# A change to a kernel

A Trainium2 kernel in raw Bass. Each change is traced through the code before it is run; then its result is given, and at the end why.

## The inputs

From the reference program:

~~~python
D_MODEL = 1024
BATCH = 1
SEQ = 512
DEPTH = 2
N_MIXERS = 2
HEAD_DIM = 128
N_MAIN_HEADS = 12
N_MEM_HEADS = 4
N_MEM = 256
INNER = (N_MAIN_HEADS + N_MEM_HEADS) * HEAD_DIM
MAIN_W = N_MAIN_HEADS * HEAD_DIM
MEM_W = N_MEM_HEADS * HEAD_DIM
RET_KEY_DIM = HEAD_DIM // 2
BLOCK_Q = 128
RET_CHUNK = 128
ROPE_BASE = 10000.0
EPS = 1e-6
NEG = -1e30
FOX_IN = 3 * MAIN_W + N_MAIN_HEADS + MEM_W + INNER
RET_IN = 2 * N_MAIN_HEADS * RET_KEY_DIM + MAIN_W + MEM_W + INNER
N_FOX = len(range(0, DEPTH, N_MIXERS))
N_RET = len(range(1, DEPTH, N_MIXERS))
DEPTH_2 = 1
GRID_W = 64
CTX_LEN = 256
D_HYENA = 512
D_GLA = D_MODEL - D_HYENA
GLA_HEADS = 4
GLA_DK = D_GLA // 2
GLA_DV = D_GLA
GLA_HEAD_DK = GLA_DK // GLA_HEADS
GLA_HEAD_DV = GLA_DV // GLA_HEADS
GATE_RANK = 16
GATE_NORMALIZER = 16.0
GLA_CHUNK = 64
SHORT_CONV = 3
FILTER_EMB = 33
FILTER_BANDS = (FILTER_EMB - 1) // 2
FILTER_HIDDEN = 64
FAST_DECAY_PCT = 0.3
SLOW_DECAY_PCT = 1.5
DECAY_TARGET = 1e-2
D_FF = 4 * D_MODEL
def setup_inputs(seed=0):
    out = dict(first_inputs(seed))
    for name, value in second_inputs(seed + 1).items():
        if name != "x":
            out[name + "_2"] = value
    return out
def setup_inputs(seed=0):
    import zlib
    import numpy as np
    out = dict(_drawn_inputs(seed))
    spreads = {}
    factors = {'mem_norm_g': 8.0,
     'ctx_2': 3.322,
     'c_ctx_2': 4.573,
     'conv_b_2': 4.389,
     'gk_w_fwd_2': 3.048,
     'gk_b_fwd_2': 8.0,
     'gk_w_bwd_2': 4.036,
     'gk_b_bwd_2': 8.0,
     'gla_norm_2': 8.0,
     'norm_mlp_2': 3.795}
    for name, (base, spread) in spreads.items():
        noise = np.random.default_rng([zlib.crc32(name.encode()), seed]).standard_normal(out[name].shape)
        drawn = base * np.exp(spread * noise) if base else spread * noise
        out[name] = __import__('jax').numpy.asarray(drawn.astype(out[name].dtype))
    for name, factor in factors.items():
        out[name] = (out[name] * factor).astype(out[name].dtype)
    return out
~~~

## The kernel

This version passes the check below. Parts that the changes do not touch are left out, as marked.

~~~python
import math
from contextlib import ExitStack
import numpy as np
import concourse.bass as bass
from concourse import mybir
ALU = mybir.AluOpType
ACT = mybir.ActivationFunctionType
AX = mybir.AxisListType
F32 = mybir.dt.float32
F32R = mybir.dt.float32r
BF16 = mybir.dt.bfloat16
U32 = mybir.dt.uint32
# ... lines 13 to 15 left out
T = 512
MAGIC = 12582912.0
# ... lines 18 to 31 left out
class Line:
# ... lines 33 to 42 left out
    def do(self, f, *a, after=(), **k):
        self.wait(*after)
        self.count.n += 1
        self.work.append((f, a, k, self.count.sem, 1))
        return (self.count, self.count.n)
    def dma(self, f, dst, src, count, after=()):
        self.wait(*after)
        count.n += 16
        self.work.append((f, (dst, src), {}, count.sem, 16))
        return (count, count.n)
# ... lines 53 to 66 left out
        self.ap, self.free = ap, ()
# ... lines 68 to 123 left out
def build(nc, a, out, stack):
    V, S, G, PE, SP = nc.vector, nc.scalar, nc.gpsimd, nc.tensor, nc.sync
# ... lines 126 to 130 left out
    def at(name, shape, kb, dt=F32, extra=0):
        return nc.alloc_sbuf_tensor_at(name, shape, dt, offset=BASE + int(kb * KB) + extra)
    pe, dve, act, pool, sp = (Line(count("s_" + n)) for n in ("pe", "dve", "act", "pool", "sp"))
# ... lines 134 to 137 left out
    s_d = [count("s_d%d" % i) for i in range(2)]
    s_c = [count("s_c%d" % i) for i in range(10)]
    s_out = count("s_out")
    psum = stack.enter_context(nc.psum_tensor("banks", [128, 8, 512], F32))
# ... lines 142 to 164 left out
    def P(name, i=0, n=1):
        o = PAR[name][0] + i
        return par[:, o:o + n]
    def copy(dst, src, after=()):
        return act.do(S.activation, dst, src, ACT.Copy, after=after)
    def copy_scaled(dst, src, scale, after=()):
        return act.do(S.activation, dst, src, ACT.Copy, scale=scale, after=after)
    def afn(dst, src, f, after=(), **k):
        return act.do(S.activation, dst, src, f, after=after, **k)
    def tt(dst, x, y, op, after=()):
        return dve.do(V.tensor_tensor, dst, x, y, op, after=after)
# ... lines 176 to 178 left out
        return dve.do(V.tensor_scalar, dst, x, s1, s2, op0, op1, after=after)
    def stt(dst, x, s, y, op0, op1, after=()):
        return dve.do(V.scalar_tensor_tensor, out=dst, in0=x, scalar=s, in1=y, op0=op0, op1=op1, after=after)
    def vcopy(dst, src, after=()):
        return dve.do(V.tensor_copy, dst, src, after=after)
    def mm(dst, w, x, start, stop, after=(), mark=False):
        f = pe.do if mark else pe.quiet
        return f(PE.matmul, dst, w, x, start=start, stop=stop, skip_group_check=True, after=after)
    def tr(dst, x, after=(), mark=False):
        f = pe.do if mark else pe.quiet
        return f(PE.transpose, dst, x, ident[:, :], after=after)
    bank = [Bank(psum[:, i, :]) for i in range(8)]
    lot = [0]
    def halves(t, h_dst, l_dst, after, bias=None):
        return low_half(t, h_dst, l_dst, high_half(t, h_dst, after, bias), after, bias)
    def high_half(t, h_dst, after, bias=None):
        if bias is None:
            return copy(h_dst, t, after=after)
        return afn(h_dst, t, ACT.Identity, bias=bias, after=after)
    def low_half(t, h_dst, l_dst, m, after, bias=None):
# ... lines 199 to 203 left out
        return tt(l_dst, t, h_dst.bitcast(F32), ALU.subtract, after=[m, *after])
# ... lines 205 to 235 left out
    def ada(g, k, s, m):
# ... lines 237 to 239 left out
        for w, c in targets:
            acc = ada_acc[w][:, :]
            if k == 0:
                m2 = ts(acc, raw[:, s, :], c[:, 0:1], None, ALU.mult, after=[m, *silu_c, *ada_free[w]])
            else:
                m2 = stt(acc, raw[:, s, :], c[:, k:k + 1], acc, ALU.mult, ALU.add, after=[m, ada_mark[w]])
# ... lines 246 to 252 left out
    def split_next():
# ... lines 254 to 266 left out
        m1 = copy(wh[:, q, :], raw[:, s, :], after=[m, *w_free[q]])
        m2 = pool.do(G.tensor_tensor, wl[:, q, :], raw[:, s, :], wh[:, q, :].bitcast(F32), ALU.subtract, after=[m1])
        raw_free[s] = [m2]
        ready[u] = m2
# ... lines 271 to 282 left out
    def features(xh, xl, kts, n, first, last, after, banks, slot=None):
        q, m = slot or take()
        w = [wh[:, q, :].rearrange("p (k n) -> p k n", k=4), wl[:, q, :].rearrange("p (k n) -> p k n", k=4)]
        for nt in range(2):
            b = banks[nt]
            for k in range(4):
                wa = w[0][:, k, 128 * nt:128 * nt + 128]
                wb = w[1][:, k, 128 * nt:128 * nt + 128]
# ... lines 291 to 294 left out
                mm(b.ap[:, 0:n], wa, xh[:, kk, 0:n], s0, False, after=af)
                mm(b.ap[:, 0:n], wb, xh[:, kk, 0:n], False, False)
                e = mm(b.ap[:, 0:n], wa, xl[:, kk, 0:n], False, last and k == 3, mark=(k == 3),
                       after=[after[kk]] if halved else ())
            banks[nt].done = e
        if slot is None:
            release(q, e)
    def tokens(xh, xl, nt_tok, kh, after, banks, slot=None):
        q, m = slot or take()
        w = [wh[:, q, :].rearrange("p (k n) -> p k n", k=4), wl[:, q, :].rearrange("p (k n) -> p k n", k=4)]
        for t in range(nt_tok):
            b = banks[t // 2]
            o = b.ap[:, 256 * (t % 2):256 * (t % 2) + 256]
            for k in range(4):
# ... lines 309 to 312 left out
                mm(o, ha, w[0][:, k, :], s0 and t % 2 == 0, False, after=af)
                mm(o, la, w[0][:, k, :], False, False)
                e = mm(o, ha, w[1][:, k, :], False, kh == 1 and k == 3, mark=(k == 3))
# ... lines 316 to 318 left out
        banks = banks or bank[0:2]
# ... lines 320 to 322 left out
        banks = banks or bank[0:2]
# ... lines 324 to 330 left out
    def slot_128(q, m, w, xh, xl, n, after, b):
        for k in range(8):
            mm(b.ap[:, 0:n], w[0][:, k, :], xh[:, k, 0:n], k == 0, False, after=[m, after[k] if after else m, *b.free])
            mm(b.ap[:, 0:n], w[0][:, k, :], xl[:, k, 0:n], False, False)
            e = mm(b.ap[:, 0:n], w[1][:, k, :], xh[:, k, 0:n], False, k == 7, mark=(k == 7))
        b.done = e
        return e
    C0 = 167.5
    T1, T2 = at("T1", [128, T], C0 + 30), at("T2", [128, T], C0 + 32)
    R = at("R", [128, T], C0 + 38)
    ACC = at("ACC", [128, T], C0 + 24)
    ACC2 = at("ACC2", [128, T], C0 + 22)
    one = eps[:, 1:2]
    M = {}
# ... lines 345 to 350 left out
    def add_square(t, n, first, after, acc=None, scale=1.0, name="acc"):
        acc = acc or ACC
        i, q, tf = temp()
        m = afn(q[:, 0:n], t, ACT.Square, after=[*after, *tf], scale=scale)
        if first:
            m = vcopy(acc[:, 0:n], q[:, 0:n], after=[m, *M.get(name + " free", [])])
        else:
            m = tt(acc[:, 0:n], acc[:, 0:n], q[:, 0:n], ALU.add, after=[m, M[name]])
        tfree[i] = [m]
        M[name] = m
    def last_square(t, after):
        i, q, tf = temp()
        M["last"] = i, q, afn(q[:, :], t, ACT.Square, after=[*after, *tf])
    def rstd(src, after, n, dim, dst, dst_free, b):
        last = M.pop("last", None)
        e = mm(b.ap[:, 0:n], ones[:, :], src, True, last is None, after=[*after, *b.free, M["cst"]], mark=True)
        if last:
            i, q, m = last
            e = mm(b.ap[:, 0:n], ones[:, :], q[:, 0:n], False, True, after=[m], mark=True)
            tfree[i] = [e]
        m = afn(dst, b.ap[:, 0:n], ACT.Ln, after=[e, M["eps"], *dst_free], scale=1.0 / dim, bias=eps[:, 0:1])
        b.free = [m]
        return e, afn(dst, dst, ACT.Exp, after=[m], scale=-0.5)
    def acc_rstd(n, free=(), b=bank[6]):
        e, m = rstd(ACC[:, 0:n], [M["acc"]], n, 1024, R[:, 0:n], [*M.get("R free", []), *free], b)
        M["acc free"] = [e]
        return m
    def normed(src, g, rm, n, xh, xl, after, bias=None, ks=range(8), before=None, scale=None):
        scale = scale or R
# ... lines 380 to 386 left out
        for k in ks:
            mb = [before(k)] if before else []
            i, t, tf = temp()
            m = stt(t[:, 0:n], src[:, k, 0:n], g(k), scale[:, 0:n], ALU.mult, ALU.mult, after=[rm, *tf, *after, *mb])
# ... lines 391 to 396 left out
        if low:
            finish_low()
            M["R free"] = [m]
# ... lines 400 to 403 left out
    RM = at("RM", [128, 256], C0 + 8)
    m_par = sp.dma(SP.dma_start, par[:, :], a["par"], s_par)
    load_raw()
    m_mem = [sp.dma(SP.dma_start, MX[:, 4 * i:4 * i + 4, :], a["memT"][:, 4 * i:4 * i + 4, :], s_mem[i])
             for i in range(2)]
    load_raw()
    m_cst = sp.dma(SP.dma_start, ident[:, :], a["cst"][:, 0:128], s_c[0])
    m_cst = sp.dma(SP.dma_start, ones[:, :], a["cst"][:, 128:256], s_c[0])
    m_cst = sp.dma(SP.dma_start, maskf[:, :], a["cst"][:, 256:384], s_c[0])
    M["cst"], M["par"] = m_cst, m_par
    load_raw()
    m_x = sp.dma(SP.dma_start, X[:, :, :], a["xT"], s_x)
    for _ in range(NRAW - 3):
        load_raw()
    m = dve.do(V.memset, eps[:, 0:1], 1e-6)
    M["eps"] = dve.do(V.memset, one, 1.0)
    mem_h = Tiles()
    split_next()
    for k in range(8):
        m = copy_scaled(MH[:, k, :], MX[:, k, :], P("gm", k), [m_mem[k // 4], m_par])
        mem_h.high.append(m)
        mem_h.append(stt(ML[:, k, :], MX[:, k, :], P("gm", k), MH[:, k, :].bitcast(F32), ALU.mult, ALU.subtract,
# ... lines 426 to 431 left out
    def mem_rstd():
        e, m = rstd(ACC[:, 0:256], [M["acc"]], 256, 1024, RM[:, :], [], bank[6])
        for t in range(2):
            e = mm(bank[7].ap[:, t:t + 1], ACC[:, 128 * t:128 * t + 128], ones[:, 0:1], t == 0, t == 1,
                   after=[*bank[7].free], mark=(t == 1))
        m2 = afn(rcol[:, 0:2], bank[7].ap[:, 0:2], ACT.Ln, after=[e], scale=1.0 / 1024, bias=eps[:, 0:1])
        bank[7].free = [m2]
        M["acc free"] = [e]
        return m, afn(rcol[:, 0:2], rcol[:, 0:2], ACT.Exp, after=[m2], scale=-0.5)
    M["kv"], x_h = [], Tiles()
    for i in range(8):
        l, j = i // 4, i % 4
        if j < 2:
# ... lines 445 to 448 left out
            e0 = tt(km[l][:, 2 * j, :], bank[0].ap[:, 0:256], RM[:, :], ALU.mult, after=[bank[0].done, m_rm])
            e1 = tt(km[l][:, 2 * j + 1, :], bank[1].ap[:, 0:256], RM[:, :], ALU.mult, after=[bank[1].done])
# ... lines 451 to 458 left out
        if i == 0:
            vcopy(identb[:, :], ident[:, :], after=[m_cst])
            M["bf"] = vcopy(maskb[:, :], maskf[:, :])
            for n, d in (("c", small["sc"]), ("cc", small["scc"])):
                m = afn(d[:, :], P(n, 0, 8), ACT.Tanh, after=[m_par], scale=0.5)
                m = ts(d[:, :], d[:, :], 1.0, 0.5, ALU.add, ALU.mult, after=[m])
                silu_c.append(tt(d[:, :], d[:, :], P(n, 0, 8), ALU.mult, after=[m, m_par]))
# ... lines 466 to 470 left out
        if 3 < i:
            ks = range(2 * i - 8, 2 * i - 6)
            part = normed(X, lambda k: P("g0", k), rm, T, HH, HL, [m_par], ks=ks)
            x_h += part
            x_h.high += part.high
    OFF = {0: 0, 1: T, 3: 896, 2: 1024}
    BK = {0: 2, 1: 3, 3: 3, 2: 4}
    Kt, Qt = at("Kt", [128, 2, T], C0), at("Qt", [128, 2, T], C0 + 4)
    Vt, Zt = at("Vt", [128, 4, 256], C0 + 8), at("Zt", [128, 2, T], C0 + 12)
    Sc, PT = at("Sc", [128, 1280], C0 + 16), at("PT", [128, 1280], C0 + 21)
    CB, CT = at("CB", [128, T], C0 + 26), at("CT", [128, T], C0 + 28)
    QSCALE = 1.0 / math.sqrt(128.0)
    mx, nmx, sm, rs = small["mx"], small["nmx"], small["sum"], small["rs"]
    def region(j):
        o = 0 if j != 3 else 384
        return bank[BK[j]], bank[BK[j]].ap[:, o:o + T - 128 * j]
    def gate_in(j, after, dst):
        i, t, tf = temp()
        m = afn(t[:, :], bank[j].ap, ACT.Tanh, after=[bank[j].done, *tf], scale=0.5)
        m = stt(dst, t[:, :], 1.0, bank[j].ap, ALU.add, ALU.mult, after=[m, *after])
        tfree[i] = [m]
        bank[j].free = [m]
        return m
    def store_v(after):
        es = []
        for t in range(2):
            dst, src = Vt[:, 2 * t:2 * t + 2, :], bank[t].ap.rearrange("p (t n) -> p t n", t=2)
# ... lines 498 to 501 left out
    def attend(h, v, b):
        for j in range(4):
            o = OFF[j]
            n = T - 128 * j
            e = mm(b.ap[:, 128 * j:T], v(j), PT[:, o:o + n], j == 0, j == 3,
                   after=[M["pt", j], *M["v"], *b.free], mark=(j == 3))
        M["o", h] = M["pt read"] = e
        M["v read"] = e
    def finish(tile, gate, gm, e, b):
        i, t, tf = temp()
        m = stt(t[:, :], b.ap, 0.5, gate, ALU.mult, ALU.mult, after=[e, *gm, *tf])
        b.free = [m]
# ... lines 514 to 516 left out
        M["z read"] = m
    def mem_scores(l, h):
        S4 = Sm.rearrange("p (i m) -> p i m", i=4)
        for i in range(4):
            b = bank[2 + i // 2]
            e = mm(b.ap[:, 256 * (i % 2):256 * (i % 2) + 256], Qt[:, h % 2, 128 * i:128 * i + 128], km[l][:, h, :],
                   i % 2 == 0, i % 2 == 1, after=[M["q", h % 2], *M["kv"], *b.free], mark=True)
            if i % 2:
                m = dve.do(V.tensor_reduce, mx[:, i - 1:i + 1], b.ap.rearrange("p (i m) -> p i m", i=2), AX.X, ALU.max,
                           after=[e, *M.get("mx free", [])])
        M["q read"] = e
        m = ts(nmx[:, 0:4], mx[:, 0:4], -1.0, None, ALU.mult, after=[m, *M.get("nmx free", [])])
        for i in range(4):
            b = bank[2 + i // 2]
            x = afn(S4[:, i, :], b.ap[:, 256 * (i % 2):256 * (i % 2) + 256], ACT.Exp, bias=nmx[:, i:i + 1],
                    accum_out=sm[:, i:i + 1], after=[m, *M.get("s read", []), *M.get("sm free", [])])
# ... lines 533 to 535 left out
        m = dve.do(V.reciprocal, rs[:, 0:4], sm[:, 0:4], after=[x])
        M["sm free"] = [m]
        for i in range(4):
            m2 = ts(S4[:, i, :], S4[:, i, :], rs[:, i:i + 1], None, ALU.mult, after=[m])
        M["s"] = m2
    def mem_turn(h):
        S4 = Sm.rearrange("p (i m) -> p i m", i=4)
        for j in range(2):
            b = bank[(4, 7)[j]]
            for i in range(4):
                e = tr(b.ap[:, 128 * i:128 * i + 128], S4[:, i, 128 * j:128 * j + 128],
                       after=[M["s"], *b.free], mark=(i == 3))
            M["pt", j] = (copy, vcopy)[j](PT[:, T * j:T * j + T], b.ap, after=[e, *M.get("pt readers", [])])
            b.free = [M["pt", j]]
        M["s read"] = [e]
    def mem_attend(l, h):
        b = bank[5]
        for j in range(2):
            e = mm(b.ap, vm[l][:, j, 128 * h:128 * h + 128], PT[:, T * j:T * j + T], j == 0, j == 1,
                   after=[M["pt", j], *b.free], mark=(j == 1))
        M["pt readers"] = [e]
        finish(12 + h, Zt[:, h % 2, :], [M["z", h % 2]], e, b)
    def project_out(l, steps):
        for n in range(4):
            for q, k in enumerate((12, 0, 4, 8)):
                deps = [M["oh", kk] for kk in range(k, k + 4)]
                features(OH, OL, range(k, k + 4), T, q == 0, q == 3, deps, bank[0:2])
                for f in steps.get((n, q), ()):
                    f()
            for j in range(2):
                t = 2 * n + j
                m = tt(X[:, t, :], X[:, t, :], bank[j].ap, ALU.add, after=[bank[j].done, m_x])
# ... lines 568 to 571 left out
                else:
                    add_square(X[:, t, :], T, t == 0, [m, *M["pt readers"]])
                if l == 1:
                    add_square(X[:, t, :], T, t == 0, [m, *M["pt readers"]], ACC2, P("gf", t), "acc2")
    def store_q(j, scale, after):
        b = bank[j]
        M["q", j] = afn(Qt[:, j, :], b.ap, ACT.Copy, after=[b.done, *after], scale=scale)
        b.free = [M["q", j]]
    def layer_mem(l, hs, free):
# ... lines 581 to 591 left out
        for j in range(2):
            store_q(j, QSCALE, [M["q read"]])
# ... lines 594 to 597 left out
        for j in range(2):
            M["z", j] = gate_in(j, [M["z read"]], Zt[:, j, :])
# ... lines 600 to 606 left out
    m = afn(CB[:, :], bank[0].ap, ACT.Abs, after=[e], bias=P("bf"))
    m2 = ts(R[:, :], bank[0].ap, P("bf"), 0.0, ALU.add, ALU.min, after=[m, *M["R free"]])
    bank[0].free = [m2]
    m = afn(CB[:, :], CB[:, :], ACT.Exp, after=[m], scale=-1.0)
    m = afn(CB[:, :], CB[:, :], ACT.Ln, after=[m], bias=one)
    m = tt(R[:, :], R[:, :], CB[:, :], ALU.subtract, after=[m, m2])
    cb_free = m
    m = dve.do(V.tensor_tensor_scan, CT[:, :], ones[:, 0:1].to_broadcast([128, T]), R[:, :], 0.0, ALU.mult, ALU.add,
               after=[m])
    M["R free"] = [m]
    M["ct"] = m
    M["cb readers"] = [cb_free]
    layer_mem(0, (), [])
    for i in range(4):
        e = tr(bank[6].ap[:, 128 * i:128 * i + 128], CT[:, 128 * i:128 * i + 128],
               after=[M["ct"], *bank[6].free], mark=(i == 3))
    cq = small["cq"][:, :].rearrange("p (i h) -> p i h", i=4)
    M["cq"] = vcopy(cq, bank[6].ap.rearrange("p (i c) -> p i c", i=4)[:, :, 0:12], after=[e])
    bank[6].free = [M["cq"]]
    M["ct"] = ts(CT[:, :], CT[:, :], -1.0, None, ALU.mult, after=[e])
    sums = nc.dram_tensor("sums_dram", (12, T), F32, kind="Internal").ap()
    m_sums = sp.dma(SP.dma_start, sums, CT[0:12, :], s_out, after=[M["ct"]])
    def load_c(h):
        if h < 12:
            M["cb"] = sp.dma(SP.dma_start, CB[:, :], sums[h:h + 1, :].to_broadcast([128, T]), s_c[9],
                             after=[m_sums, *M["cb readers"]])
    load_c(0)
    def fox_scores(h):
# ... lines 635 to 637 left out
        for i in (3, 2, 0, 1):
            b, n = bank[BK_Q[i]], 128 * (i + 1)
            o = b.ap[:, OFF_Q[i]:OFF_Q[i] + n]
            mm(o, Qt[:, j, 128 * i:128 * i + 128], Kt[:, j, 0:n], i != 0, False,
               after=[M["q", j], M["k", j], *b.free])
            done[i] = mm(o[:, 128 * i:n], identb[:, :], maskb[:, :], False, True, after=[M["bf"]], mark=True)
        M["q read"] = M["k read"] = done[1]
        done[2] = done[0]
        free = {2: [], 3: [], 4: []}
        for i in (3, 2, 0, 1):
            b, n = bank[BK_Q[i]], 128 * (i + 1)
            s = Sc[:, OFF_S[i]:OFF_S[i] + n]
            m = stt(s, b.ap[:, OFF_Q[i]:OFF_Q[i] + n], cq[:, i, h:h + 1], CB[:, 0:n], ALU.add, ALU.add,
                    after=[done[i], cb, M["cq"], *M["s read"]])
            free[BK_Q[i]] = [m]
            mr = dve.do(V.tensor_reduce, mx[:, i:i + 1], s, AX.X, ALU.max, after=[m])
            mn = ts(nmx[:, i:i + 1], mx[:, i:i + 1], -1.0, None, ALU.mult, after=[mr, *M["nmx free"]])
            x = afn(s, s, ACT.Exp, bias=nmx[:, i:i + 1], accum_out=sm[:, i:i + 1], after=[mn, *M["sm free"]])
        for i in (2, 3, 4):
            bank[i].free = free[i]
        M["cb readers"] = [m]
        load_c(h + 1)
        M["nmx free"] = [x]
        m = dve.do(V.reciprocal, rs[:, 0:4], sm[:, 0:4], after=[x])
        M["sm free"] = [m]
        for i in (3, 2, 0, 1):
            s = Sc[:, OFF_S[i]:OFF_S[i] + 128 * (i + 1)]
            m2 = ts(s, s, rs[:, i:i + 1], None, ALU.mult, after=[m])
        M["s"] = m2
    BK_Q = {3: 2, 2: 3, 0: 3, 1: 4}
    OFF_Q = {3: 0, 2: 0, 0: 384, 1: 0}
    OFF_S = {3: 0, 2: T, 0: 896, 1: 1024}
    def fox_turn(h):
        for j in (0, 1, 3, 2):
            b, o = region(j)
            for i in range(j, 4):
                e = tr(o[:, 128 * (i - j):128 * (i - j) + 128], Sc[:, OFF_S[i] + 128 * j:OFF_S[i] + 128 * j + 128],
                       after=[M["s"], *b.free], mark=(i == 3))
            if j == 1:
                continue
            bb, n, o0, js = (bank[2], T, 0, [0]) if j == 0 else (bank[3], T, T, [1, 3]) if j == 3 else (bank[4], 256, 1024, [2])
            m = (copy, vcopy)[j == 3](PT[:, o0:o0 + n], bb.ap[:, 0:n], after=[e, *M["pt readers"]])
            for x in js:
                M["pt", x] = m
            bb.free = [m]
        M["s read"] = [e]
    def main_attend(h, b):
        attend(h, lambda j: Vt[:, j, 128 * (h % 2):128 * (h % 2) + 128], b)
        M["pt readers"] = [M["pt read"]]
    def fox_attend(h):
        main_attend(h, bank[5])
        finish(h, Zt[:, h % 2, :], [M["z", h % 2]], M["o", h], bank[5])
    for p in range(6):
        unit_f(HH, HL)
        for j in range(2):
            f = (copy, vcopy)[j]
            M["k", j] = f(Kt[:, j, :], bank[j].ap, after=[bank[j].done, *([M["k read"]] if p else [])])
            bank[j].free = [M["k", j]]
        if p:
            fox_turn(2 * p - 1)
        else:
            mem_turn(3)
        unit_f(HH, HL)
        for j in range(2):
            store_q(j, QSCALE, [M["q read"]])
        if p:
            fox_attend(2 * p - 1)
        else:
            mem_attend(0, 3)
        fox_scores(2 * p)
        unit_t(HH, HL)
        store_v([M["v read"]] if p else [])
        fox_turn(2 * p)
        unit_f(HH, HL)
        for j in range(2):
            M["z", j] = gate_in(j, [M["z read"]], Zt[:, j, :])
        fox_attend(2 * p)
        fox_scores(2 * p + 1)
    project_out(0, {(0, 0): [lambda: fox_turn(11)], (0, 1): [lambda: fox_attend(11)]})
    M["R free"] = [M["v read"], *M["R free"]]
    def next_h(g, bias=None, extra=()):
        rm = acc_rstd(T)
# ... lines 720 to 726 stand in the diff
    SQ = at("SQ", [128, T], C0 + 28)
    COS, SIN = at("COS", [128, T], 144), at("SIN", [128, T], 146)
    m_cos = sp.dma(SP.dma_start, COS[:, :], a["rot"][:, 0:T], s_c[1], after=[M["pe"]])
    m_cos = sp.dma(SP.dma_start, SIN[:, :], a["rot"][:, T:2 * T], s_c[1])
    d_free = [[M["pe"], M["x", 7]], [M["pe"], M["x", 7]]]
    M["d"] = {}
    def load_d(h):
        if h < 12:
            M["d"][h] = sp.dma(SP.dma_start, DT[h % 2][:, :], a["dec"][h], s_d[h % 2], after=d_free[h % 2])
# ... lines 736 to 743 stand in the diff
        mq = copy(QX[:, :], bank[0].ap, after=[bank[0].done, *fr, *M.get("qx free", [])])
        mk = ts(KX[:, :], bank[1].ap, 0.125, None, ALU.mult, after=[bank[1].done, *fr, *M.get("kx free", [])])
        bank[0].free, bank[1].free = [mq], [mk]
        for b in range(4):
            o, i = 32 * b, 32 * (b ^ 1)
            sq = sp.dma(SP.dma_start, QS[o:o + 32, :], QX[i:i + 32, :], s_sw[0], after=[mq, *M.get("kx free", [])])
        for b in range(4):
            o, i = 32 * b, 32 * (b ^ 1)
            sk = sp.dma(SP.dma_start, KS_[o:o + 32, :], KX[i:i + 32, :], s_sw[1], after=[mk])
# ... lines 753 to 760 stand in the diff
        m1 = tt(t[:, :], KX[:, :], COS[:, :], ALU.mult, after=[mk, *tf])
        m2 = tt(KS_[:, :], KS_[:, :], SIN[:, :], ALU.mult, after=[sk])
# ... lines 763 to 795 stand in the diff
    for p in range(6):
        unit_f(HH, HL)
        if p:
            ret_attend(2 * p - 1)
        else:
            mem_turn(3)
            mem_attend(1, 3)
        rotate(p)
        if p:
            ret_square(2 * p - 1)
# ... lines 806 to 830 stand in the diff
        e = mm(bank[2].ap, FW[:, l, :], fs["src"][:, :], True, True, after=[fs["m"], *bank[2].free], mark=True)
        m = ts(FH[:, :], bank[2].ap, P("fb", l), P("fr"), ALU.add, ALU.mult, after=[e, *loads])
        bank[2].free = [m]
        m2 = ts(FA[:, :], FH[:, :], 0.5 / math.pi, MAGIC, ALU.mult, ALU.add, after=[m])
        m2 = ts(FA[:, :], FA[:, :], MAGIC, None, ALU.subtract, after=[m2])
        m = stt(FH[:, :], FA[:, :], -TWO_PI_HI, FH[:, :], ALU.mult, ALU.add, after=[m2])
        m = stt(FH[:, :], FA[:, :], -TWO_PI_LO, FH[:, :], ALU.mult, ALU.add, after=[m])
        m = ts(FH[:, :], FH[:, :], PI_BELOW, -PI_BELOW, ALU.min, ALU.max, after=[m])
        fs["m"] = afn(FH[:, :], FH[:, :], ACT.Sin, after=[m])
# ... lines 840 to 847 stand in the diff
        fs["w"] = [m1]
        if t == 0:
            m1 = dve.do(V.memset, A1[0:1, :], 0.0, after=[m1])
        tt(UR[:, t, :], FA[:, :], A1[:, :], ALU.add, after=[m1, m0, M["v read"], M["z read"]])
        m = tt(US[:, t, :], FA[:, :], A1[:, :], ALU.subtract)
        for d, y in enumerate((FA, A1)):
            i, q, tf = temp()
            m = afn(q[:, :], y[:, :], ACT.Square, after=[m1, m0, *tf])
            if t == 0 and d == 0:
                m = vcopy(EN[:, :], q[:, :], after=[m])
            else:
                m = tt(EN[:, :], EN[:, :], q[:, :], ALU.add, after=[m, M["en"]])
            M["en"] = m
            tfree[i] = [m]
        fs["hp"].append(m)
    chs = small["tq"][:, 0:4]
    def filter_norm():
        for c in range(4):
            e = mm(bank[4].ap[:, c:c + 1], EN[:, 128 * c:128 * c + 128], ones[:, 0:1], c == 0, c == 3,
                   after=[M["en"], *bank[4].free], mark=(c == 3))
        m = afn(chs, bank[4].ap[:, 0:4], ACT.Ln, after=[e], bias=eps[:, 0:1])
        bank[4].free = [m]
# ... lines 870 to 876 stand in the diff
        steps[at_step] = [lambda i=i: filter_taps(i)]
    project_out(1, steps)
    m_hp, en_read = fs["hp"], fs["en"]
    PEL = bank[1].done
    FT, IT = at("FT", [128, 4, 2, 256], 124), at("IT", [128, 2, 2, T], 132)
    KS = at("KS", [128, 8, T], 140)
    UT = at("UT", [128, 4, T], 156)
    UK = at("UK", [128, 4, T], C0 + 16)
    X1 = at("X1", [128, 2, T], C0 + 26)
    m_ft = sp.dma(SP.dma_start, FT[:, :, :, :], a["dft"], s_c[4], after=[PEL])
    m_it = sp.dma(SP.dma_start, IT[:, :, :, :], a["idft"], s_c[8])
    gx, gxc, gx2, gfx = small["gx"], small["gxc"], small["gx2"], small["gfx"]
    m_gx = stt(gx[:, :], mod[:, 8:16], 1.0, P("gmix", 0, 8), ALU.add, ALU.mult, after=ada_done)
    stt(gx2[:, :], mod[:, 32:40], 1.0, P("gmlp", 0, 8), ALU.add, ALU.mult)
    tt(gfx[:, :], gx[:, :], P("gf", 0, 8), ALU.mult, after=[m_gx])
    M["gx"] = stt(gxc[:, :], modc[:, 8:16], 1.0, P("gmix", 0, 8), ALU.add, ALU.mult)
    e2 = mm(bank[7].ap, ones[:, :], ACC2[:, :], True, True, after=[M["acc2"], *bank[7].free], mark=True)
    rm = acc_rstd(T)
    i, t, tf = temp()
    m = tt(t[:, :], R[:, :], R[:, :], ALU.mult, after=[rm, *tf])
    m = tt(t[:, :], bank[7].ap, t[:, :], ALU.mult, after=[m, e2])
    bank[7].free, tfree[i] = [m], [m]
    R2 = at("R2", [128, T], C0 + 20)
    m = afn(R2[:, :], t[:, :], ACT.Ln, after=[m], scale=1.0 / 1024, bias=eps[:, 0:1])
    tfree[i] = [m]
    m = afn(R2[:, :], R2[:, :], ACT.Exp, after=[m], scale=-0.5)
    rm2 = tt(R2[:, :], R2[:, :], R[:, :], ALU.mult, after=[m])
    x_done = M["x", 7]
    def phases(x_cos, x_sin, ft, after, banks):
        es = []
        for n, (x, cs, k0) in enumerate(((x_cos, 0, 0), (x_cos, 0, 2), (x_sin, 1, 0), (x_sin, 1, 2))):
            b = banks[n]
            for k in (k0, k0 + 1):
                e = mm(b.ap, FT[:, k, cs, 128 * ft:128 * ft + 128], x[:, k, :], k == k0, k == k0 + 1,
                       after=[m_ft, *after, *b.free], mark=(k == k0 + 1))
            es.append(e)
        return es
    banks = [bank[2:6], [bank[6], bank[7], bank[0], bank[1]]]
    es = [phases(UR, US, ft, [m_hp[-1]], banks[ft]) for ft in range(2)]
    def keep_spectrum(ft):
        for n in range(4):
            b = banks[ft][n]
            b.free = [(copy, vcopy)[n % 2](KS[:, 4 * ft + n, :], b.ap, after=[es[ft][n], PEL])]
            M["k", ft, n] = b.free[0]
    def beside(k):
        if k == 4:
            keep_spectrum(0)
        return rm2
    x_h = normed(X, lambda k: gfx[:, k:k + 1], rm2, T, HH, HL, [PEL, M["gx"]], lambda k: mod[:, k:k + 1],
                 before=beside, scale=R2)
    r2_read = M["R free"][0]
    keep_spectrum(1)
    for k in range(2):
        e = mm(bank[4].ap[0:1, :], FT[:, k, 1, 0:1], UR[:, k, :], k == 0, k == 1, after=[*bank[4].free], mark=(k == 1))
    M["k", 0, 2] = vcopy(KS[0:1, 2, :], bank[4].ap[0:1, :], after=[e, M["k", 0, 2]])
    bank[4].free = [M["k", 0, 2]]
    k_done = e
    for k in range(8):
        M["x", k] = stt(X[:, k, :], X[:, k, :], P("gf", k), R[:, :], ALU.mult, ALU.mult, after=[rm, x_done, r2_read])
    M["R free"] = [M["x", 7]]
    def conv(j, c, dst, after):
        b3, d3 = (v.rearrange("p (r w) -> p r w", w=64) for v in (bank[j].ap, dst))
        m = afn(dst, bank[j].ap, ACT.Identity, after=[bank[j].done, *after], scale=P("cw", 12 + c), bias=P("cb", c))
        m = stt(d3[:, :, 1:64], b3[:, :, 0:63], P("cw", c), d3[:, :, 1:64], ALU.mult, ALU.add, after=[m])
        m = stt(d3[:, :, 0:63], b3[:, :, 1:64], P("cw", 24 + c), d3[:, :, 0:63], ALU.mult, ALU.add, after=[m])
        bank[j].free = [m]
        return m
    X0 = at("X0", [128, 4, T], 100)
    def turn_u(c, m):
        b = bank[2 + c]
        for k in range(4):
            ut = UT[:, c, :].rearrange("p (n two) -> p two n", two=2)[:, k // 2, 128 * (k % 2):128 * (k % 2) + 128]
            e = tr(b.ap[:, 128 * k:128 * k + 128], ut, after=[m, *b.free], mark=(k == 3))
        M["uk", c] = (copy, vcopy)[c % 2](UK[:, :, 128 * c:128 * c + 128], b.ap.rearrange("p (k q) -> p k q", k=4),
                                          after=[e, k_done, r2_read])
        b.free = [M["uk", c]]
    x0, turns, x1_read = [], [], []
    for half in range(2):
        o = 2 - 2 * half
        unit_f(HH, HL, T, x_h, bank[o:o + 2])
        x1 = [conv(o + j, 4 + 2 * half + j, X1[:, j, :], [M["acc free"][0], m_hp[-1], k_done, e2, *x1_read]) for j in range(2)]
# ... lines 958 to 962 left out
        for j in range(2):
# ... lines 964 to 966 left out
            m = tt(UT[:, c, :], t[:, :], X1[:, j, :], ALU.mult, after=[m, x1[j], en_read])
# ... lines 968 to 975 left out
    Y = at("Y", [128, 8, T], C0)
    TM = [at("TM%d" % n, [128, T], 116 + 2 * n) for n in range(4)]
    tm_free, tm_turn = [[PEL], [PEL], [PEL], [PEL]], [0]
    def times(b, k, after, dst=None):
        if dst is not None:
            return None, dst, tt(dst, b.ap, k, ALU.mult, after=after)
        tm_turn[0] += 1
        n = tm_turn[0] % 4
        return n, TM[n][:, :], tt(TM[n][:, :], b.ap, k, ALU.mult, after=[*after, *tm_free[n]])
    pool_seen = []
    def product(ft, banks, es):
# ... lines 987 to 989 left out
        for n, op, parts in ((2, ALU.add, ((ec, kez), (ez, kec), (oc, koz), (oz, koc))),
                             (3, ALU.add, ((ec, koz), (ez, koc), (oc, kez), (oz, kec))),
# ... lines 992 to 995 left out
            n1, t1, m1 = times(parts[1][0][0], parts[1][1], [parts[1][0][1]])
            if n % 2:
                m0 = pool.do(G.tensor_tensor, y, y, t1, ALU.add, after=[m0, m1, *pool_seen])
                pool_seen[:] = [m0]
            else:
                m0 = tt(y, y, t1, ALU.add, after=[m0, m1])
            tm_free[n1] = [m0]
            n2, t2, m2 = times(parts[2][0][0], parts[2][1], [parts[2][0][1]])
            n3, t3, m3 = times(parts[3][0][0], parts[3][1], [parts[3][0][1]])
            if ft == 0 and n == 0:
                m3 = tt(Y[0:1, 2, :], t2[0:1, :], t3[0:1, :], ALU.subtract, after=[m3, m2, M["y", 0, 2]])
                M["y", 0, 2] = m3
            m3 = tt(t2, t2, t3, ALU.add, after=[m2, m3])
            if ft == 0 and n == 1:
                m3 = M["y", 0, 3] = vcopy(Y[0:1, 3, :], t2[0:1, :], after=[m3, M["y", 0, 3]])
            if ft == 0 and n < 2:
                m3 = dve.do(V.memset, t2[0:1, :], 0.0, after=[m3])
            tm_free[n3] = [m3]
            m = pool.do(G.tensor_tensor, y, y, t2, op, after=[m3, m0])
            tm_free[n2] = [m]
            M["y", ft, n] = m
        for b in banks:
            b.free = [m2, m3]
    banks = [[bank[6], bank[7], bank[2], bank[3]], [bank[4], bank[5], bank[6], bank[7]]]
# ... lines 1020 to 1026 left out
    unit_f(HH, HL, banks=og_banks)
    CX = at("CX", [128, 8, 256], 140)
    m_cx = sp.dma(SP.dma_start, CX[:, :, :], a["ctxT"], s_c[5], after=[M["y", ft, n] for ft in range(2) for n in range(4)])
    YH, YL = at("YH", [128, 8, T], 92, F32R), at("YL", [128, 8, T], 108, F32R)
    inverse = []
    for c in range(4):
        b = bank[4 + c]
        for odd in range(2):
            for cs in range(2):
                for ft in range(2):
                    last = odd == 1 and cs == 1 and ft == 1
                    e = mm(b.ap[:, 256 * odd:256 * odd + 256], Y[:, 4 * ft + 2 * cs + odd, 128 * c:128 * c + 128],
                           IT[:, ft, cs, 256 * odd:256 * odd + 256], odd + cs + ft == 0, last,
                           after=[M["y", ft, 2 * cs + odd], m_it, *b.free], mark=last)
        inverse.append(e)
    def hyena_out(c):
        b = bank[4 + c]
        i, t, tf = temp()
        m = afn(t[:, :].rearrange("p (n two) -> p two n", two=2), b.ap.rearrange("p (two n) -> p two n", two=2),
                ACT.Copy, after=[inverse[c], M["chs"], *tf], scale=chs[:, c:c + 1])
        b.free = [m]
        m = stt(t[:, :], UT[:, c, :], P("hb", c), t[:, :], ALU.mult, ALU.add, after=[m])
        m = tt(t[:, :], t[:, :], X0[:, c, :], ALU.mult, after=[m, *x0])
# ... lines 1050 to 1057 left out
    OG, LG = at("OG", [128, 4, T], C0), at("LG", [128, 2, 4, 256], C0 + 8)
    KC, VC = at("KC", [128, 2, 256], C0 + 16), at("VC", [128, 2, T], C0 + 18)
    LC, GC = at("LC", [128, 2, 2, 256], C0 + 22), at("GC", [128, 256], C0 + 26)
    MS = at("MS", [128, 6, 128], C0 + 34)
# ... lines 1062 to 1069 left out
    cx_read = M["R free"][0]
    features(HH, HL, range(4, 8), T, False, True, (), bank[0:2])
    for j in range(2):
        m = act.do(S.activation, qT[:, j, :], bank[j].ap, ACT.Copy, scale=0.125, after=[bank[j].done, cx_read])
        bank[j].free = [m]
# ... lines 1075 to 1079 left out
    wide = [x0_read, cx_read, M["acc free"][0]]
    m_gw = sp.dma(SP.dma_start, GW[:, :, :], a["gkw"], s_c[6], after=wide)
    m_ms = sp.dma(SP.dma_start, MS[:, :, :], a["masks"], s_c[7])
# ... lines 1083 to 1087 left out
    bank[4].free = [m]
    g1 = dve.do(V.memset, GR[32:33, :], 1.0, after=[m])
    m = copy(GC[:, :], bank[5].ap[:, 0:256], after=[e])
    bank[5].free = [m]
    g2 = dve.do(V.memset, GC[32:33, :], 1.0, after=[m])
    def log_gates(b, src, t0, d, dst, ready):
        for t in range(2):
            e = mm(b.ap[:, 256 * t:256 * t + 256], src[:, 128 * (t0 + t):128 * (t0 + t) + 128], GW[:, d, :], t == 0, t == 1,
                   after=[ready, m_gw, *b.free], mark=(t == 1))
        i, t, tf = temp()
        m = afn(t[:, :], b.ap, ACT.Abs, after=[e, *tf])
        m = afn(t[:, :], t[:, :], ACT.Exp, after=[m], scale=-1.0)
        m = afn(t[:, :], t[:, :], ACT.Ln, after=[m], bias=one)
        m = stt(dst, b.ap, 0.0, t[:, :], ALU.min, ALU.subtract, after=[m, *wide])
        tfree[i] = [m]
        b.free = [m]
# ... lines 1104 to 1120 left out
        bank[j].free = [M["kT", j]]
    M["kc"] = copy(KC[:, :, :], bank[4].ap.rearrange("p (t n) -> p t n", t=2), after=[bank[4].done, *wide])
    bank[4].free = [M["kc"]]
    both_gates(0)
    for half in range(2):
        both(0, False, bank[4])
        both(1, False, bank[4])
        cols = slice(256 * half, 256 * half + 256)
# ... lines 1129 to 1133 left out
        bank[4].free = [M["vc", half]]
        if half == 0:
            both_gates(1)
        if half == 0:
            for j in range(2):
                b = bank[5 + j]
                for k in range(4):
                    e = tr(b.ap[:, 128 * k:128 * k + 128], kT[:, j, 128 * k:128 * k + 128],
                           after=[M["kT", j], *b.free], mark=(k == 3))
# ... lines 1143 to 1161 left out
    for d in range(2):
        for x in (KE[d][0][64:128, :, :], KE[d][1][0:64, :, :]):
            zd = pool.do(G.memset, x, 0.0, after=[h_dead, zd])
        ke_free[d] = [zd]
    for d in range(2):
        for x in (QG[d][0][64:128, :], QG[d][1][0:64, :]):
            zd = pool.do(G.memset, x, 0.0, after=[zd])
        qg_free[d] = [zd]
    for d in range(2):
        zd = pool.do(G.memset, AT[d][:, :], 0.0, after=[zd])
# ... lines 1172 to 1178 left out
    def gla_decays(i, d):
        hc = slice(128 * i, 128 * i + 128)
        b = bank[d]
        for t in range(4):
            e = mm(b.ap[:, 128 * t:128 * t + 128], LG[:, d, t, hc], MS[:, d, :], t == 0, t == 3,
                   after=[M["lg"], m_ms, *b.free], mark=(t == 3))
        M["ep", d] = afn(EP[d][:, :], b.ap, ACT.Exp, after=[e, h_dead, *ep_free[d]], scale=0.0625)
        n, x, xf = em()
        m = afn(x[:, :], b.ap, ACT.Exp, after=[e, *xf], scale=-0.0625)
        b.free = [m]
# ... lines 1189 to 1191 left out
    def gla_scale(i, d):
        n, x, m = M["em", d]
        tt(QG[d][0][0:64, :], qT[0:64, i, :], EP[d][0:64, :], ALU.mult, after=[M["ep", d], M["qT", i], *qg_free[d]])
        M["qg", d] = tt(QG[d][1][64:128, :], qT[64:128, i, :], EP[d][64:128, :], ALU.mult)
        M["qk", d] = pool.do(G.tensor_tensor, KI[d][:, :], kT[:, i, :], x[:, :], ALU.mult,
                             after=[m, M["kT", i], *qg_free[d], pool_last()])
        em_free[n] = [M["qk", d]]
    def gla_ends(i, d):
        hc = slice(128 * i, 128 * i + 128)
        b = bank[6 + d]
        for t in range(4):
            e = mm(b.ap[:, 128 * t:128 * t + 128], MS[:, 2 + d, :], LG[:, d, t, hc], t == 0, t == 3,
                   after=[M["lg"], m_ms, *b.free], mark=(t == 3))
        n, x, xf = em()
        m2 = afn(x[:, :], b.ap, ACT.Exp, after=[e, *xf], scale=0.0625)
        b.free = [m2]
        e3 = x[:, :].rearrange("p (t n) -> p t n", t=4)
        tt(KE[d][0][0:64, :, :], KK[0:64, :, hc], e3[0:64], ALU.mult, after=[m2, M["kk", i], *ke_free[d]])
        M["ke", d] = tt(KE[d][1][64:128, :, :], KK[64:128, :, hc], e3[64:128], ALU.mult)
        em_free[n] = [M["ke", d]]
    def gla_context(i, d):
        hc = slice(128 * i, 128 * i + 128)
        b = bank[2 + d]
        seq = ((0, 4, 0), (0, None, 1), (1, 4, 1)) if d == 0 else ((0, 5, 0), (1, 5, 1), (1, None, 0))
        for n, (t, mk, s) in enumerate(seq):
            e = mm(b.ap[:, 128 * t:128 * t + 128], MS[:, mk, :] if mk else ones[:, :], LC[:, d, s, hc], n == 0, n == 2,
                   after=[M["lg"], m_ms, *b.free], mark=(n == 2))
        x = KEC[d][:, :, :]
        m = afn(x, b.ap[:, 0:256].rearrange("p (t n) -> p t n", t=2), ACT.Exp, after=[e, *M.get(("kec free", d), [h_dead])],
                scale=0.0625)
        b.free = [m]
        M["kec", d] = tt(x, x, KC[:, :, hc], ALU.mult, after=[m, M["kc"]])
    def gla_start(i, d):
        b = bank[2 + d]
        for t in range(2):
            e = mm(b.ap[:, 0:256], KEC[d][:, t, :], VC[:, t, 256 * i:256 * i + 256], t == 0, t == 1,
                   after=[M["kec", d], M["vc", i], *b.free], mark=(t == 1))
        M["kec free", d] = [e]
        M["ss", d] = vcopy(SS[d][:, 0, :], b.ap[:, 0:256], after=[e, *s_free])
        b.free = [M["ss", d]]
    def gla_step(i, d, n):
        c = n if d == 0 else 7 - n
        b = bank[6 + d]
        e = mm(b.ap[:, 0:256], KE[d][c % 2][:, c // 2, :], VV[:, c // 2, 256 * i:256 * i + 256], True, True,
               after=[M["ke", d], *vs, *b.free], mark=True)
        last = 64 * c + (63 if d == 0 else 0)
        M["ss", d] = stt(SS[d][:, n + 1, :], SS[d][:, n, :], EP[d][:, last:last + 1], b.ap[:, 0:256],
                         ALU.mult, ALU.add, after=[e, M["ss", d], M["ep", d]])
        b.free = [M["ss", d]]
    def gla_scores(h):
        for d in range(2):
            b = bank[2 + d]
            for t in range(4):
                c = slice(128 * t, 128 * t + 128)
                e = mm(b.ap[:, c], KI[d][:, c], QG[d][h][:, c], t == 0, t == 3,
                       after=[M["qk", d], M["qg", d], *b.free], mark=(t == 3))
            mask = MS[:, d:d + 1, :].bitcast(U32).to_broadcast([128, 4, 128])
            m = dve.do(V.copy_predicated, AT[d][:, :].rearrange("p (t n) -> p t n", t=4), mask,
# ... lines 1250 to 1252 left out
    def gla_output(i, h):
        head = 2 * i + h
        b = bank[(4, 5)[h]]
        for d in range(2):
            for t in range(4):
                c = slice(128 * t, 128 * t + 128)
                e = mm(b.ap[:, c], VV[:, t, 128 * head:128 * head + 128], AT[d][:, c], d == 0 and t == 0, False,
                       after=[M["at", d], *vs, *b.free], mark=(t == 3))
            at_free[d] = [e]
        for d in range(2):
            for n in range(8):
                c = n if d == 0 else 7 - n
                e = mm(b.ap[:, 64 * c:64 * c + 64], SS[d][:, n, 128 * h:128 * h + 128], QG[d][h][:, 64 * c:64 * c + 64],
                       False, d == 1 and n == 7, after=[M["ss", d]], mark=(d == 1 and n == 7))
        it, t, tf = temp()
        M["gsq"] = (it, t, e, afn(t[:, :], b.ap, ACT.Square, after=[e, *tf]))
        return e
    def gla_rstd(h):
        it, t, e, m = M["gsq"]
        M["gr", 0], M["gr", 1] = rstd(t[:, :], [m], T, 128, R[:, :], M["R free"], bank[(6, 4)[h]])
    def gla_norm(i, h):
# ... lines 1274 to 1277 left out
        m = stt(R[:, :], R[:, :], P("gn"), OG[:, head, :], ALU.mult, ALU.mult, after=[m, M["og", head]])
        it, t, tf = temp()
        m = stt(t[:, :], b.ap, 0.5, R[:, :], ALU.mult, ALU.mult, after=[m, *tf])
        b.free = [m]
        M["R free"] = [m]
# ... lines 1283 to 1316 left out
    for n in range(4):
# ... lines 1318 to 1320 left out
        for j in range(2):
            t = 2 * n + j
            m = stt(X[:, t, :], bank[j].ap, mod[:, 16 + t:17 + t], X[:, t, :], ALU.mult, ALU.add, after=[bank[j].done])
# ... lines 1324 to 1327 left out
            else:
                add_square(X[:, t, :], T, t == 0, [m, *(M["acc free"] if t == 0 else ())])
# ... lines 1330 to 1335 left out
    def up(g):
        for n in range(4):
            unit_f(HH, HL, T, x_h)
            for j in range(2):
                i, t, tf = temp()
                m = afn(t[:, :], bank[j].ap, ACT.Relu, after=[bank[j].done, *tf])
# ... lines 1342 to 1371 left out
    sp.wait(stored)
# ... lines 1373 to 1388 left out
def constants():
# ... lines 1390 to 1420 left out
    fz = np.concatenate([z, np.tile(delta[None], (128, 1))], 1)
# ... lines 1422 to 1425 left out
def layout(x):
# ... lines 1427 to 1472 left out
    fo = np.zeros((128, 1024), f32)
# ... lines 1474 to 1493 left out
~~~

## The check

Each version is built for the chip and then run in the instruction-level simulator with its race detector on. The run must end, and the outputs must be finite and agree with the reference within bounds. A version can fail by a data race, a semaphore race, a deadlock, NaN or inf, wrong values, a read of memory that it has not written, or a refusal by the build. The simulator fills memory that was never written with NaN and refuses most reads of bytes that still belong to an earlier tile.

## Change 1, to the kernel above

~~~diff
--- before.py
+++ after.py
@@ -720,7 +720,8 @@
         return normed(X, g, rm, T, HH, HL, [M["x", 7], M["pe"], *extra], bias)
     M["pe"] = bank[1].done
     hs = next_h(lambda k: P("g1", k))
-    QA, QB, KR = at("QA", [128, T], C0), at("QB", [128, T], C0 + 2), at("KR", [128, T], C0 + 4)
+    QR, KR = at("QR", [128, T], C0), at("KR", [128, T], C0 + 4)
+    PT2 = [PT, at("PTodd", [128, 1280], 156)]
     QX, KX = at("QX", [128, T], C0 + 6), at("KX", [128, T], C0 + 16)
     QS, KS_ = at("QS", [128, T], C0 + 18), at("KSw", [128, T], C0 + 26)
     DT = [at("D%d" % i, [128, T], C0 + 34 + 2 * i) for i in range(2)]
@@ -736,8 +737,6 @@
     layer_mem(1, hs, [M["pe"]])
     for h in range(2):
         load_d(h)
-    m = dve.do(V.memset, QA[64:128, :], 0.0, after=[M["pe"], M["acc free"][0]])
-    M["zq"] = dve.do(V.memset, QB[0:64, :], 0.0)
     M["sk read"] = M["q read"]
     def rotate(p):
         fr = [M["sk read"], M["s read"][0]]
@@ -753,8 +752,7 @@
         i, t, tf = temp()
         m1 = tt(t[:, :], QX[:, :], COS[:, :], ALU.mult, after=[mq, m_cos, *tf])
         m2 = tt(QS[:, :], QS[:, :], SIN[:, :], ALU.mult, after=[sq])
-        tt(QA[0:64, :], t[0:64, :], QS[0:64, :], ALU.add, after=[m1, m2, M["sk read"], M["zq"]])
-        M["q"] = tt(QB[64:128, :], t[64:128, :], QS[64:128, :], ALU.add)
+        M["q"] = tt(QR[:, :], t[:, :], QS[:, :], ALU.add, after=[m1, m2, M["sk read"], M["acc free"][0]])
         tfree[i] = [M["q"]]
         M["qx free"] = [M["q"]]
         i, t, tf = temp()
@@ -763,33 +761,50 @@
         M["k"] = tt(KR[:, :], t[:, :], KS_[:, :], ALU.add, after=[m1, m2])
         tfree[i] = [M["k"]]
         M["kx free"] = [M["k"]]
-    def ret_scores(h):
-        qx = (QA, QB)[h % 2]
+    PLACE = {0: (2, 0, 5, 0), 1: (3, 0, 4, 0), 3: (3, 384, 4, 384), 2: (2, 0, 5, 0)}
+    def ret_scores(p):
         e = {}
-        for j in (0, 1, 3, 2):
-            b, o = region(j)
-            e[j] = mm(o, KR[:, 128 * j:128 * j + 128], qx[:, 128 * j:T], j != 3, True,
-                      after=[M["q"], M["k"], *b.free], mark=True)
-        M["sk read"] = e[2]
-        e[1] = e[3]
-        for j in (0, 1, 3, 2):
-            b, o = region(j)
+        def one(j, odd):
+            i, o = PLACE[j][2 * odd:2 * odd + 2]
+            rows = slice(64 * odd, 64 * odd + 64)
+            e[j, odd] = mm(bank[i].ap[:, o:o + T - 128 * j], KR[rows, 128 * j:128 * j + 128], QR[rows, 128 * j:T], j != 3,
+                           True, after=[M["q"], M["k"], *bank[i].free], mark=True)
+        def keep(j, odd):
+            i, o = PLACE[j][2 * odd:2 * odd + 2]
             n = T - 128 * j
-            M["pt", j] = tt(PT[:, OFF[j]:OFF[j] + n], o, DT[h % 2][:, 0:n], ALU.mult,
-                            after=[e[j], M["d"][h], *M["pt readers"]])
+            M["pt", j, odd] = tt(PT2[odd][:, OFF[j]:OFF[j] + n], bank[i].ap[:, o:o + n], DT[odd][:, 0:n], ALU.mult,
+                                 after=[e[j, odd], M["d"][2 * p + odd], *M["pt readers", odd]])
             if j != 1:
-                b.free = [M["pt", j]]
-        d_free[h % 2] = [M["pt", 2]]
-        load_d(h + 2)
+                bank[i].free = [M["pt", j, odd]]
+        for js in ((0,), (1, 3), (2,)):
+            for odd in range(2):
+                for j in js:
+                    one(j, odd)
+                for j in js:
+                    e[j, odd] = e[js[-1], odd]
+            for odd in range(2):
+                for j in js:
+                    keep(j, odd)
+        M["sk read"] = e[2, 1]
+        for odd in range(2):
+            d_free[odd] = [M["pt", 2, odd]]
+            load_d(2 * p + 2 + odd)
     def ret_attend(h):
         b = bank[(5, 7)[h % 2]]
-        main_attend(h, b)
+        for j in range(4):
+            n = T - 128 * j
+            e = mm(b.ap[:, 128 * j:T], Vt[:, j, 128 * (h % 2):128 * (h % 2) + 128], PT2[h % 2][:, OFF[j]:OFF[j] + n],
+                   j == 0, j == 3, after=[M["pt", j, h % 2], *M["v"], *b.free], mark=(j == 3))
+        M["o", h] = M["v read"] = e
+        M["pt readers", h % 2] = M["pt readers"] = [e]
     def ret_square(h):
         b = bank[(5, 7)[h % 2]]
         M["sq"] = afn(SQ[:, :], b.ap, ACT.Square, after=[M["o", h], *M.get("sq free", [M["pe"]])])
+    def ret_rstd(h):
+        e, M["rn"] = rstd(SQ[:, :], [M["sq"]], T, 128, R[:, :], M["R free"], bank[6])
+        M["sq free"] = [e]
     def ret_norm(h):
-        e, m = rstd(SQ[:, :], [M["sq"]], T, 128, R[:, :], M["R free"], bank[6])
-        M["sq free"] = [e]
+        m = M["rn"]
         m = tt(R[:, :], R[:, :], Zt[:, h % 2, :], ALU.mult, after=[m, M["z", h % 2]])
         finish(h, R[:, :], [m], m, bank[(5, 7)[h % 2]])
         M["R free"] = [M["z read"]]
@@ -806,25 +821,30 @@
         unit_t(HH, HL)
         store_v([M["v read"]])
         if p:
+            ret_rstd(2 * p - 1)
+        else:
+            M["pt readers", 0] = M["pt readers", 1] = M["pt readers"]
+        ret_scores(p)
+        if p:
             ret_norm(2 * p - 1)
-        ret_scores(2 * p)
         unit_f(HH, HL)
         for j in range(2):
             M["z", j] = gate_in(j, [M["z read"]], Zt[:, j, :])
         ret_attend(2 * p)
         ret_square(2 * p)
-        ret_scores(2 * p + 1)
+        ret_rstd(2 * p)
         ret_norm(2 * p)
     UR, US = at("UR", [128, 4, T], C0), at("US", [128, 4, T], C0 + 8)
     FW = at("FW", [128, 3, 128], C0 + 18)
     FO, FH, EN = at("FO", [128, 1024], 156), at("FH", [128, T], 160), at("EN", [128, T], 162)
     FA, FZ, DEL = at("FA", [128, T], C0 + 26), at("FZ", [128, T], C0 + 34), at("DEL", [128, T], C0 + 36)
     A1 = at("A1", [128, T], C0 + 16)
-    loads = [M["pt", 2], M["sk read"], M["k"]]
+    loads = [M["pt", 2, 1], M["sk read"], M["k"]]
     sp.dma(SP.dma_start, FW[:, :, :], a["fw"], s_c[2], after=loads)
     m_f = sp.dma(SP.dma_start, FZ[:, :], a["fz"][:, 0:T], s_c[2])
-    m_fo = sp.dma(SP.dma_start, FO[:, :], a["fo"], s_c[3])
-    m_fo = sp.dma(SP.dma_start, DEL[:, :], a["fz"][:, T:2 * T], s_c[3])
+    m_del = sp.dma(SP.dma_start, DEL[:, :], a["fz"][:, T:2 * T], s_c[3])
+    def load_fo():
+        fs["fo"] = sp.dma(SP.dma_start, FO[:, :], a["fo"], s_d[0], after=[M["v read"]])
     fs = {"src": FZ, "m": m_f, "hp": []}
     W = FZ
     def filter_layer(l):
@@ -840,8 +860,8 @@
         fs["src"], fs["w"] = FH, [e]
     def filter_taps(t):
         es = [mm(bank[2 + d].ap, FH[:, 128 * t:128 * t + 128], FO[:, T * d:T * d + T], True, True,
-                 after=[fs["m"], m_fo, *bank[2 + d].free], mark=True) for d in range(2)]
-        m_w = afn(W[:, :], DEL[:, :], ACT.Exp, after=[m_fo, *fs["w"]], scale=P("nt", t))
+                 after=[fs["m"], fs["fo"], *bank[2 + d].free], mark=True) for d in range(2)]
+        m_w = afn(W[:, :], DEL[:, :], ACT.Exp, after=[m_del, *fs["w"]], scale=P("nt", t))
         m0 = tt(FA[:, :], bank[2].ap, W[:, :], ALU.mult, after=[es[0], m_w, *fs["hp"][-1:]])
         m1 = tt(A1[:, :], bank[3].ap, W[:, :], ALU.mult, after=[es[1], m_w])
         bank[2].free, bank[3].free = [m0], [m1]
@@ -870,7 +890,7 @@
         m = afn(chs, chs, ACT.Exp, after=[m], scale=-0.5)
         M["chs"] = ts(chs, chs, 4.0 / 1024.0, None, ALU.mult, after=[m])
         fs["en"] = e
-    steps = {(0, 0): [lambda: ret_attend(11), lambda: ret_square(11)], (0, 1): [lambda: ret_norm(11)], (3, 1): [filter_norm]}
+    steps = {(0, 0): [lambda: ret_attend(11), lambda: ret_square(11)], (0, 1): [lambda: ret_rstd(11), lambda: ret_norm(11), load_fo], (3, 1): [filter_norm]}
     for i, at_step in enumerate(((1, 0), (1, 1), (1, 2))):
         steps[at_step] = [lambda i=i: filter_layer(i)]
     for i, at_step in enumerate(((2, 0), (2, 1), (2, 2), (3, 0))):
~~~

### Trace

1. Hunks in order.
 - Setup: `QA`,`QB` become one `QR` at C0. `PTodd` (1280 fp32, 5 KiB) is added at 156, listed as `PT2[1]`.
 - The two memsets and `M["zq"]` go.
 - `rotate`: one full 128-partition add writes `QR`, waiting also on `M["acc free"][0]`.
 - `ret_scores(p)` does two heads, with 64-row operands, on banks 2,3 (even) and 5,4 (odd). Keys become `M["pt", j, odd]` and `M["pt readers", odd]`.
 - `ret_attend` has its `main_attend` call inlined. `ret_norm` splits into `ret_rstd` (bank 6, `R`) and `ret_norm`.
 - The loop is reordered. `loads` names `M["pt", 2, 1]`.
 - `FO` loads later through `load_fo` on `s_d[0]`; `DEL` stays alone on `s_c[3]`.
 - `filter_taps` waits on `fs["fo"]` and `m_del`; `steps` at (0,1) is extended.

2. Who guarded C0 before the memsets went? Their waits were `M["pe"]` and `M["acc free"][0]`. The new `QR` add waits on `M["sk read"]`, at p=0 the `M["q read"]` of the layer-1 memory scores. That is a TensorE mark issued after `project_out(0)`, so the single PE counter covers `M["pe"]`. Matmuls complete in program order per the Trainium skill's TensorE page. `acc free` is kept. All 128 rows of `QR` are written and each matmul takes only its head's 64 rows, so no zero padding is needed.

3. Are the 64-row operands the same arithmetic? Before, the even head read `QA` with rows 64-127 zero, and `QB` mirrored it. Now `rows = slice(64*odd, 64*odd+64)` is applied to both `KR` and `QR`, so the dropped terms are exactly the zero products. Both operands start at partition 0 or 64, which the TensorE page allows as row tile positions. The output starts at partition 0 with 128 rows, column tile 0. Legal on what is printed.

4. Can two row tiles write one PSUM bank at once? The TensorE queue for one p is: (0,even) bank 2, (0,odd) bank 5, (1,even) and (3,even) bank 3, (1,odd) and (3,odd) bank 4, (2,even) bank 2, (2,odd) bank 5. Even heads use only 2 and 3, odd heads only 4 and 5. Bank 5 next takes the full-row `ret_attend(2p)`, which waits on `bank[5].free`, set by `keep(2, 1)`, which waited on the matmul. Closed by `PLACE`.

5. Written bits: j=0, 1 and 2 have start True. j=3 has start False at column 384 of the bank whose bits j=1 cleared, and j=1 writes columns 0-383. Columns 384-511 are clear, so j=3 overwrites. Column sums: 384+128=512, within the bank. j=2 has 256 columns with start True after the bank was read.

6. Does VectorE read bank 3 while j=3 is written there? `e[j, odd] = e[js[-1], odd]` makes `keep(1, ·)` wait for the j=3 matmul. `if j != 1` frees the bank only after `keep(3, ·)`. For j=2 on bank 2, the wait is `bank[2].free=[pt 0,0]`; on bank 5, `[pt 0,1]`. No overlap.

7. Entry state of banks 4 and 5. At p=0, `mem_turn(3)` leaves `bank[4].free` at its copy, and `finish` in `mem_attend` frees bank 5. At p=3, bank 5 was last freed by `ret_norm(4)`, called before `ret_scores(3)`; bank 4 by `keep(3, 1)` of p=2. Last trip p=5 leaves bank 4 free at `pt 3,1`, which `filter_norm` waits on.

8. PT buffers. At p=0 both reader keys come from `M["pt readers"]`, set by `mem_attend(1,3)`. At p=3, `ret_scores` waits for `ret_attend(4)` on even and `ret_attend(5)` on odd; both calls precede it. `ret_attend(5)` runs at the head of p=3, before `store_v` and before the new scores, so it reads the p=2 V tile and the p=2 PTodd. The offsets 0, 512, 896, 1024 with lengths 512, 384, 128, 256 fill 1280 exactly.

9. DT: `M["d"][2*p+odd]` with `DT[odd]`; 0 and 1 are loaded before the loop. `load_d(2p+2+odd)` waits on `pt 2,odd`, the last reader. p=5 asks for 12 and 13, which are skipped. `keep(2, 1)` is the last DVE read of either DT, so the `FZ` (C0+34) and `DEL` (C0+36) DMAs after `loads` are ordered.

10. Who else owns 156 to 161? `FO` is 156-160, `FH` 160-162, `EN` 162-164. PTodd's j=2 part (elements 1024-1279) lies at 160-161, under `FH`. Does `FH` overwrite data that `ret_attend(11)` still needs? `filter_layer(0)` runs at step (1,0); its write `m = ts(FH...)` waits on a bank-2 matmul `e` issued after `ret_attend(11)` at (0,0). PE completes in order, so it is safe. `FO` is now loaded after `M["v read"]`, which at (0,1) is `ret_attend(11)`. The placement of tensors in the omitted lines 142-164 is unseen. The old code loaded `FO` at 156 after only the ret scores, so 156-160 was already dead then; whether something is still live at p=0 is not shown. `COS`,`SIN` at 144-148 do not touch it.

11. Is `s_d[0]` safe for `FO`? Heads 0,2,..,10 give 96; `FO` makes 112. The last wait for 96 is in `keep(·, 0)` of p=5. `M["v read"]` follows `ret_attend(11)`, whose PT inputs come from later DVE work. No transfer shares the semaphore in flight, the hazard the Trainium skill's DMA page warns of. `m_del` keeps its own 16 on `s_c[3]`.

12. Does the SP wait for `M["v read"]` block weight loads that PE needs? The wait names work already traced; loads required by `ret_attend(11)` and earlier precede it in SP order. Every wait points backwards in program order, so no cycle. `fs["fo"]` is set at (0,1), before the taps at (2,0), and `fs` exists before `project_out(1, steps)`.

13. Split norm. p=3: `ret_rstd(5)` writes `R` after `R free` from `ret_norm(4)`; `ret_norm(5)` consumes `M["rn"]`, reads the old `Zt[:,1]`, then `gate_in` overwrites Zt waiting on `z read`. Then `ret_square(6)` waits on `sq free` and `ret_rstd(6)` on `R free` of `ret_norm(5)`. Head 5 in bank 7 is freed by `finish` before `ret_attend(7)`. Scores in between touch neither bank 6 nor 7, and not `R`. Closed.

14. Overwrites later: `ACC` (C0+24) and `ACC2` (C0+22) lie over the even `PT`; `add_square` waits on `M["pt readers"]`, which the chained assignment keeps at the newest attend, head 11. `UR` over `QR` and `KR` waits on `v read`, a later PE mark than `sk read` (`e[2, 1]`), which in turn covers every score matmul. In `rotate`, the `KR` add follows the guarded `QR` add on DVE.

15. Weighing: the riskiest new access is PTodd at 156-161 against `FO` and `FH`, closed by `after=[M["v read"]]` and by the PE order of the first filter matmul. The remaining doubt is the unseen occupant of that range at p=0. No printed line yields a fault, so the forecast is a pass.

Verdict before the run: it passes the check (chance of passing: 82 in 100).

### Result

The version passed the check. It also gave the right result on a Trainium2 chip.

## Why change 1 passed

A near version failed with a data race:

~~~text
PsumBankConflict: PSUM bank conflict (core 0): DVE READ(banks) and the earlier PE WRITE(banks) both use PSUM bank 3, partitions 0-31, and nothing orders them: the earlier instruction is PE instruction #3214 and engine DVE is only synchronized with PE instructions through #3213.
Prior Instruction I-3697 :  PE Matmult out=[dt.float32@banks_set+1920:[[4096, 128], [1, 128]]] in=[dt.float32@QR_103_set+384:[[512, 64], [1, 128]], dt.float32@KR_104_set+384:[[512, 64], [1, 128]]] start_tensor_calc=False stop_tensor_calc=True tile_size=(64, 128) tile_position=(0, 0)  update:S[s_pe]++1
[cut]
~~~

From that version to this one:

~~~diff
--- before.py
+++ after.py
@@ -781,4 +781,6 @@
                 for j in js:
                     one(j, odd)
+                for j in js:
+                    e[j, odd] = e[js[-1], odd]
             for odd in range(2):
                 for j in js:
~~~

The fragile place is bank 3 (and bank 4 for the odd head). With `PLACE`, the j=1 product fills columns 0-383 and the j=3 product columns 384-511 of one bank. `keep(1, odd)` reads the first part on VectorE while TensorE may still be writing the second. The rule, from the Trainium skill's PSUM page and the message, is that two engines must be ordered by bank and quadrant, not by address.

The lines `for j in js:` / `e[j, odd] = e[js[-1], odd]` make `keep(1, odd)` wait for the later matmul. The near version lacks them. Its message names the pair's write: `banks_set+1920` is 3·512+384, that is bank 3 at column 384, 128 columns wide, with `QR_103_set+384` as operand: j=3, even head, at `tile_position=(0, 0)`. VectorE was synchronized only through PE #3213, while the write is #3214, so the reading instruction is likely `keep(1, 0)`. The old kernel had the same protection as `e[1] = e[3]`.

TensorE's different row tiles also stay apart: even heads write banks 2 and 3, odd heads 5 and 4.

The trace in hindsight. Step 6 decided it: it names the line `e[j, odd] = e[js[-1], odd]` and the bank it protects; step 4 covers the row tiles.

Step 7 is right that `keep(3, 1)` of p=2 last freed bank 4. 

Step 10 left the occupant of 156 to 161 before p=0 open, and step 3 took the 64-row operands as legal; the pass settles both for the simulator, and the right result on the chip supports them there. Step 12 leans on the left-out lines of the weight loader.

To carry over. When score products of two tiles share a PSUM bank and the loop that computes them is rewritten, check that the first read of the bank waits for the last matmul into it that does not itself wait for that read, not only for the one whose columns it reads.
